# A change to a kernel

A Trainium2 kernel in raw Bass. Each change is traced through the code before it is run; then its result is given, and at the end why.

## The inputs

From the reference program:

~~~python
D_MODEL = 1024
BATCH = 1
SEQ = 256
DEPTH = 2
HEAD_DIM = 64
BLOCK_Q = 128
ROPE_THETA = 10000.0
LN_EPS = 1e-5
N_SB_HEADS = D_MODEL // (2 * HEAD_DIM)
N_DSA_HEADS = D_MODEL // (2 * HEAD_DIM)
N_IDX_HEADS = 4
IDX_DIM = 64
DSA_TOPK_MAX = 256
N_DIFF_HEADS = D_MODEL // (2 * HEAD_DIM)
DIFF_DIM = HEAD_DIM
D_FF = ((-(-8 * D_MODEL // 3)) + 255) // 256 * 256
SB_W = N_SB_HEADS * HEAD_DIM
DSA_W = N_DSA_HEADS * HEAD_DIM
EVEN_SPLITS = (SB_W, SB_W, SB_W, DSA_W, HEAD_DIM, HEAD_DIM, N_IDX_HEADS * IDX_DIM, IDX_DIM, N_IDX_HEADS)
EVEN_IN = sum(EVEN_SPLITS)
EVEN_OUT = SB_W + DSA_W
DIFF_W = N_DIFF_HEADS * 2 * DIFF_DIM
N_EVEN = (DEPTH + 1) // 2
N_ODD = DEPTH // 2
ALPHA = (2 * DEPTH) ** 0.25
BETA = (8 * DEPTH) ** -0.25
F32 = jnp.float32
DEPTH_2 = 1
N_META = 16
HGRN_HEADS = 8
HGRN_EXPAND = 128
HGRN_FDIM = HGRN_HEADS * HGRN_EXPAND
HGRN_VDIM = D_MODEL
HGRN_HEAD_V = HGRN_VDIM // HGRN_HEADS
CONV_DIM = D_MODEL
CONV_WIDTH = 3
D_FF_2 = 2816
FFN_CONV_WIDTH = 3
def setup_inputs(seed=0):
    out = dict(first_inputs(seed))
    for name, value in second_inputs(seed + 1).items():
        if name != "x":
            out[name + "_2"] = value
    return out
def setup_inputs(seed=0):
    import zlib
    import numpy as np
    out = dict(_drawn_inputs(seed))
    spreads = {}
    factors = {'lam_q1': 187.456,
     'lam_k1': 36.576,
     'lam_q2': 8.0,
     'lam_k2': 8.0,
     'subln_g': 8.0,
     'lb_param_2': 8.0,
     'attn_norm_w_2': 2.86,
     'hgrn_norm_w_2': 31.603,
     'ffn_norm_w_2': 13.736,
     'ffn_conv_b_2': 20.764,
     'final_norm_w_2': 21.499}
    for name, (base, spread) in spreads.items():
        noise = np.random.default_rng([zlib.crc32(name.encode()), seed]).standard_normal(out[name].shape)
        drawn = base * np.exp(spread * noise) if base else spread * noise
        out[name] = jnp.asarray(drawn.astype(out[name].dtype))
    for name, factor in factors.items():
        out[name] = (out[name] * factor).astype(out[name].dtype)
    return out
~~~

## The kernel

This version passes the check below. Parts that the changes do not touch are left out, as marked.

~~~python
import math
from contextlib import ExitStack
import numpy as np
import concourse.bass as bass
from concourse import mybir
F32 = mybir.dt.float32
F32R = mybir.dt.float32r
I32 = mybir.dt.int32
ALU = mybir.AluOpType
ACT = mybir.ActivationFunctionType
P = 128
D = 1024
KT = D // P
T1 = 256
META = 16
T2 = META + T1
FF = 2816
FT = FF // P
UNIT = 1024
RAW = 8
SPLIT = 4
LEAD = 3
DEPTH = 2
# ... lines 24 to 31 left out
LEVELS = (64, 32, 16, 8, 4, 2, 1)
ROUND = 1.5 * 2.0 ** 23
SEGMENTS = [
# ... lines 35 to 61 left out
START, SPLIT_UNITS = starts()
MOD_UNITS = SEGMENTS[0][1]
LATE_UNITS = 8
SECTIONS = 6 * DEPTH
SIDE = SECTIONS - 3
# ... lines 67 to 129 left out
def build(nc, weights, side_weights, xT, metaT, vecs, consts, positions, out):
    with ExitStack() as ctx:
        def sb(name, shape, dt=F32, on=ctx):
            return on.enter_context(nc.sbuf_tensor(name, shape, dt))
        def sem(name):
            return ctx.enter_context(nc.semaphore(name))
        raw = sb("raw", [P, RAW, UNIT])
        whi = sb("whi", [P, SPLIT, UNIT], F32R)
        wlo = sb("wlo", [P, SPLIT, UNIT], F32R)
        x = sb("x", [P, KT, T2])
        xa = sb("xa", [P, KT, T1])
        cst = sb("cst", [P, NCST])
        vec = sb("vec", [P, NVEC])
        mods = sb("mods", [P, 2 * 6 * KT])
        small = sb("small", [P, 96])
        affine = sb("affine", [P, 3, 4, KT])
# ... lines 146 to 154 stand in the diff
        meta_pairs = sb("meta_pairs", [META, HEADS, META])
        with ExitStack() as ffn:
            hhi = sb("hhi", [P, KT, T2], F32R, ffn)
            hlo = sb("hlo", [P, KT, T2], F32R, ffn)
            ahi = sb("ahi", [P, FT, T2], F32R, ffn)
            alo = sb("alo", [P, FT, T2], F32R, ffn)
        free_hhi = sb("free_hhi", [P, KT * T2])
        free_hlo = sb("free_hlo", [P, KT * T2])
# ... lines 163 to 180 stand in the diff
        def rec_tok(n):
            return side_conv[0:META, 0:D] if n == 0 else free_hhi[:, D * (n - 1):D * n]
        def state(n):
            return free_hlo[:, D * n:D * n + D]
# ... lines 185 to 188 left out
        load_done = [sem(f"load_done{n}") for n in range(RAW // 2)]
        acc_free = [sem(f"acc_free{n}") for n in range(4)]
        names = """hi_ready lo_ready units_done small_loaded cst_loaded x_loaded pos_loaded act_step dve_step pool_step
            csilu_ready first_used side_loaded0 side_loaded1 side_done side_used mods_done mods_ready affine_ready xa_ready x_norm h_f32 hhi_ready h_ready angles_ready trig_ready
            mean_ready d_ready sq_ready var_ready std_ready vt_mm vt_read rope_mm rope_done
# ... lines 194 to 200 left out
        S = {n: sem(n) for n in names}
        (hi_ready, lo_ready, units_done, small_loaded, cst_loaded, x_loaded, pos_loaded, act_step, dve_step, pool_step,
         csilu_ready, first_used, side_loaded0, side_loaded1, side_done, side_used, mods_done, mods_ready, affine_ready, xa_ready, x_norm, h_f32, hhi_ready, h_ready, angles_ready, trig_ready,
         mean_ready, d_ready, sq_ready, var_ready, std_ready, vt_mm, vt_read, rope_mm, rope_done,
# ... lines 205 to 218 left out
        def lin(i, m, per=8):
            return m if i is None else i * per + m
# ... lines 221 to 226 left out
            def wait(self, back=0):
                self.eng.wait_ge(self.s, lin(self.i, self.n - back, self.per))
        def each(eng, n, fn, head=0, tail=0, steps=None, per=0):
# ... lines 230 to 233 left out
            if rounds:
                first = steps.n if steps else 0
# ... lines 236 to 247 left out
        def unit_loaded(eng, i, m):
            c = (m + MOD_UNITS + (LATE_UNITS if m >= SEG["even"] else 0)) // RAW + 1
            eng.wait_ge(load_done[((m + MOD_UNITS) % RAW) // 2], lin(i, 16 * c, 16))
# ... lines 251 to 265 left out
        SEG = {name: n for name, n, _ in SEGMENTS}
# ... lines 267 to 270 left out
        def _(sp):
            sp.dma_start(vec[:, :], vecs).then_inc(small_loaded, 16)
            sp.dma_start(pos[:, :], positions.partition_broadcast(P)).then_inc(pos_loaded, 16)
            slots = RAW // 2
            def load(s, chunk):
                sp.dma_start(raw[:, 2 * s:2 * s + 2, :].rearrange("p a b -> p (a b)"), weights[chunk])\
                    .then_inc(load_done[s], 16)
# ... lines 278 to 283 left out
            for name, n, kind in SEGMENTS:
                first, split0, _ = START[name]
                chunks = min(n // 2, CHUNKS - slots - first // 2)
                def follow(i, j):
                    if kind == "mod":
                        sp.wait_ge(first_used, lin(i, (MOD_UNITS if name == "late" else 0) + 2 * j + 2))
                    else:
                        sp.wait_ge(lo_ready, lin(i, split0 + 2 * j + 2))
                    load((first // 2 + j) % slots, lin(i, first // 2 + j + slots, slots))
# ... lines 293 to 306 left out
        def _(act):
            st = Steps(act, act_step)
            A = nc.scalar.activation
            def split(i, m):
# ... lines 311 to 313 left out
                A(whi[:, m % SPLIT, :], raw[:, (m + MOD_UNITS) % RAW, :], ACT.Copy).then_inc(hi_ready, 1)
            def prime(seg):
                for m in range(LEAD):
                    split(None, START[seg][1] + m)
# ... lines 318 to 324 stand in the diff
            def copy_hi(H, t):
                for n in range(KT):
                    act.wait_ge(h_f32, 8 * H + n + 1)
                    A(hhi[:, n, 0:t], tile[:, n % 4, 0:t], ACT.Copy).then_inc(hhi_ready, 1)
            def norm(L, t, eps, deviations=True):
                view = x[:, :, T2 - t:T2]
                nc.scalar.preload_act_table_set("natural_log_exp_and_others")
                for half in range(2):
# ... lines 333 to 336 left out
                    elif L == 5:
                        for n in range(4 * half, 4 * half + 4):
                            acc_read(act, None, START["out2"][2] + n)
# ... lines 340 to 343 left out
                    sq = big[:, 0, 4 * half * t:4 * half * t + 4 * t].rearrange("p (k t) -> p k t", k=4)
# ... lines 345 to 362 left out
            act.wait_ge(small_loaded, 32)
            A(small[:, 0:KT], V("c", 0, KT), ACT.Silu).then_inc(csilu_ready, 1)
            act.wait_ge(angles_ready, 1)
            A(trig[:, 0, :], tile[:, 2, 0:T1], ACT.Sin).then_inc(trig_ready, 1)
# ... lines 367 to 374 stand in the diff
                    unit_done(act, i, m0 + j)
                    A(qkv[:, mine(i, j), 0:T1], acc[(a0 + j) % 4][:, 0:T1], ACT.Copy)\
                        .then_inc(acc_free[(a0 + j) % 4], 1)
                segment(seg, unit)
            to_qkv("even")
# ... lines 380 to 390 left out
            for h in range(HEADS):
# ... lines 392 to 394 left out
                e = lev[:, 0, 384 * (h % 2):384 * (h % 2) + 384]
# ... lines 396 to 400 left out
                if h >= 1:
                    stick_weights(h - 1)
                if h >= 3 and h % 2 == 1:
# ... lines 404 to 409 stand in the diff
                    act.wait_ge(idx_mm, 2 * qt + n + 1)
                    A(big[:, qt, 2 * n * w:2 * n * w + 2 * w], acc[2 * qt + n][:, 0:2 * w], ACT.Relu,
                      scale=0.125).then_inc(relu_done, 1)
            def softmax(t0, turns, comps, after):
                for t in range(turns + 3 * comps):
                    if t < turns:
                        w = P * ((t // comps) % 2 + 1)
                        act.wait_ge(s_masked, t0 + t + 1)
                        s = lev[:, 1, 256 * (t % 8):256 * (t % 8) + w]
                        A(s, s, ACT.Exp, bias=small[:, 16 + t % 8:17 + t % 8], scale=-1.0,
                          accum_out=small[:, 24 + t % 8:25 + t % 8]).then_inc(p_exp, 1)
                    g, r = divmod(t - 3 * comps + 1, comps)
                    if g >= 0 and r == 0 and g < 16:
# ... lines 423 to 428 left out
                        A(lev[:, 2, half], turned[g % 2][:, 0:w], ACT.Copy).then_inc(pt_ready, 1)
# ... lines 430 to 438 left out
            def ffn_tiles(seg, f, t):
                _, m0, a0 = START[seg]
# ... lines 441 to 444 left out
                def unit(i, j):
                    k = j // 2
                    if j % 2 == 0:
                        unit_done(act, i, m0 + j)
                        if k >= 2:
                            acc_read(act, i, a0 + j - 3)
                        A(side[:, k % 2, 0:t], acc[(a0 + j) % 4][:, 0:t], ACT.Silu)\
# ... lines 452 to 454 left out
                segment(seg, unit, head=4)
# ... lines 456 to 466 left out
            A(small[:, 52:54], aux[3][:, 0:2], ACT.Exp).then_inc(lam_exp, 1)
# ... lines 468 to 471 left out
            def diff_square(h):
                act.wait_ge(o_copied, h + 1)
                A(big[:, 1, 256 * h:256 * h + 256], big[:, 0, 256 * h:256 * h + 256], ACT.Square).then_inc(o_sq, 1)
# ... lines 475 to 479 left out
            for n in range(6):
# ... lines 481 to 487 left out
                if n >= 2:
                    k = n - 2
                    act.wait_ge(on_f32, k + 1)
                    A(hhi[:, 2 * k:2 * k + 2, 0:T1],
                      big[:, 0, 512 * k:512 * k + 512].rearrange("p (k t) -> p k t", k=2), ACT.Copy).then_inc(o_hi, 1)
# ... lines 493 to 501 left out
            def conv_unit(i, j):
# ... lines 503 to 506 left out
                if r == 0:
                    if k >= 2:
                        acc_read(act, i, a0c + j - 7)
                    A(side[:, k % 2, :], bank[:, 0:T2], ACT.Copy).then_inc(acc_free[(a0c + j) % 4], 1)
# ... lines 511 to 516 left out
            def gate_unit(i, j):
                k, r = divmod(j, 2)
                unit_done(act, i, m0g + j)
                if r == 0:
                    if k >= 2:
                        act.wait_ge(conv_out, 8 + k - 1)
                    A(side[:, k % 2, :], acc[(a0g + j) % 4][:, 0:T2], ACT.Sigmoid).then_inc(sig_ready, 1)
# ... lines 524 to 533 left out
            def qfv_unit(i, j):
                unit_done(act, i, m0q + j)
                b = (a0q + j) % 4
                if j < 8:
# ... lines 538 to 541 left out
                    A(side[:, j % 2, :], acc[b][:, 0:T2], ACT.Sigmoid).then_inc(sig_ready, 1)
# ... lines 543 to 546 left out
                else:
                    A(big[:, 2, (j - 16) * T2:(j - 15) * T2], acc[b][:, 0:T2], ACT.Copy).then_inc(acc_free[b], 1)
# ... lines 549 to 568 left out
            A(small[:, 80:88], G[:, :, META + P - 1], ACT.Exp).then_inc(last_exp, 1)
            for n in range(4):
                act.wait_ge(kd_mm, n + 1)
                rows = META if n < 2 else P
                A(lev[0:rows, 1, 512 * n:512 * n + 512], aux[n][0:rows, :], ACT.Copy).then_inc(kd_read, 1)
# ... lines 574 to 576 left out
            for h in range(HEADS):
                act.wait_ge(out_mm, h + 1)
                A(lev[:, 0, T2 * h:T2 * h + T2], acc[h % 4][:, 0:T2], ACT.Square).then_inc(head_sq, 1)
            for h in range(HEADS + 2):
                if h < HEADS:
# ... lines 582 to 584 left out
                    st(A(side[:, h % 2, :], aux[h % 2][:, 0:T2], ACT.Ln, bias=RMS_EPS))
                if 1 <= h <= HEADS:
                    st.wait(1 if h < HEADS else 0)
                    A(side[:, (h - 1) % 2, :], side[:, (h - 1) % 2, :], ACT.Exp, scale=-0.5).then_inc(head_std, 1)
# ... lines 589 to 591 left out
            segment("out2", lambda i, j: None)
            norm(5, T2, RMS_EPS, False)
            copy_hi(5, T2)
            _, m0f, a0f = START["ffn2"]
            def silu(i, k):
# ... lines 597 to 599 left out
                A(side[:, k % 2, :], conv[:, k % 2, :], ACT.Silu).then_inc(gate_act, 1)
# ... lines 601 to 615 left out
            segment("ffn2", ffn2_unit, head=4)
            high(None, FT - 2)
            high(None, FT - 1)
            segment("down2", lambda i, j: None)
            norm(6, T1, RMS_EPS, False)
        @block.vector
        def _(dve):
            st = Steps(dve, dve_step)
            v = nc.vector
            def split(i, m):
                dve.wait_ge(hi_ready, lin(i, m + 1))
                v.tensor_tensor(wlo[:, m % SPLIT, :], raw[:, (m + MOD_UNITS) % RAW, :], whi[:, m % SPLIT, :].bitcast(F32),
                                ALU.subtract).then_inc(lo_ready, 1)
            def prime(seg):
                for m in range(LEAD):
                    split(None, START[seg][1] + m)
# ... lines 632 to 638 stand in the diff
                    fn(i, j)
                each(dve, SEG[seg], unit, max(head, 4 if m0 == 0 else 0), LEAD if seg in ("even", "down2") else 0, steps, per)
            def low(dst, src, high):
                return v.tensor_tensor(dst, src, high.bitcast(F32), ALU.subtract)
            def add_mods(group, sections, parts):
                dve.wait_ge(mods_done, sections)
                for n, (a, b, one) in enumerate(parts):
                    bias = V("b_mod", a, b - a)
                    ins = v.scalar_tensor_tensor(mods[:, a:b], aux[3][:, a:b], float(one), bias, ALU.add, ALU.add)
                    if n == len(parts) - 1:
                        ins.then_inc(mods_ready, 1)
                dve.wait_ge(mods_ready, group)
# ... lines 651 to 660 left out
            MODULATION = {0: (0, 0), 1: (0, 3), 2: (1, 0), 3: (1, 3)}
            def modulate(H, n):
                layer, s = MODULATION[H]
                v.tensor_scalar(tile[:, n % 4, 0:T1], x[:, n, META:T2], M(layer, s + 1, n), M(layer, s, n),
                                ALU.mult, ALU.add).then_inc(h_f32, 1)
# ... lines 666 to 671 left out
            def prepare_affine(L):
                layer, s_ = MODULATION[L + 1]
                scale, shift = M(layer, s_ + 1, 0, 8), M(layer, s_, 0, 8)
# ... lines 675 to 677 left out
                v.tensor_tensor(affine[:, L, 1, :], affine[:, L, 1, :], shift, ALU.add).then_inc(affine_ready, 1)
# ... lines 679 to 707 left out
            st(v.tensor_scalar(turns, ang, 1.0 / (2 * math.pi), ROUND, ALU.mult, ALU.add))
            st.wait()
            st(v.tensor_scalar(turns, turns, -ROUND, None, ALU.add))
            for part in TWO_PI:
                st.wait()
                st(v.scalar_tensor_tensor(ang, turns, -part, ang, ALU.mult, ALU.add))
# ... lines 714 to 719 left out
            v.tensor_scalar(tile[:, 2, 0:T1], tile[:, 2, 0:T1], -1.0, math.pi / 2, ALU.mult, ALU.add)\
                .then_inc(angles_ready, 1)
            st(v.tensor_tensor(small[:, 72:80], V("lb", 0, KT), V("lb", KT, KT), ALU.max))
            st.wait()
            v.tensor_tensor(small[:, 56:64], V("lb", 0, KT), small[:, 72:80], ALU.subtract)
            v.tensor_tensor(small[:, 64:72], V("lb", KT, KT), small[:, 72:80], ALU.subtract).then_inc(lb_diff, 1)
            dve.wait_ge(lb_exp, 1)
            st(v.tensor_tensor(small[:, 72:80], small[:, 56:64], small[:, 64:72], ALU.add))
            st.wait()
            st(v.reciprocal(small[:, 72:80], small[:, 72:80]))
            st.wait()
            st(v.tensor_tensor(small[:, 56:64], small[:, 56:64], small[:, 72:80], ALU.mult))
            st.wait()
            st(v.tensor_scalar(small[:, 64:72], small[:, 56:64], -1.0, 1.0, ALU.mult, ALU.add))
            st(v.tensor_scalar(small[:, 48:49], V("subln_g"), 1.0 - LAMBDA_INIT, None, ALU.mult))
# ... lines 735 to 738 left out
            st(v.memset(mod_sums[0], 0.0))
            st(v.memset(mod_sums[1], 0.0))
            dve.wait_ge(csilu_ready, 1)
            st.wait()
            for u in range(MOD_UNITS):
                if u % 2 == 0:
                    dve.wait_ge(load_done[(u % RAW) // 2], 16 * (u // RAW + 1))
                if u >= 1:
                    dve.wait_ge(first_used, u)
# ... lines 748 to 773 stand in the diff
                    t_ = qkv[:, tr, 0:T1]
                    src = acc[r_ % 4][:, 256:512] if doubled else t_
                    a, b = big[:, 2, 512 * (r_ % 2):512 * (r_ % 2) + 256], big[:, 2, 512 * (r_ % 2) + 256:512 * (r_ % 2) + 512]
                    st(v.tensor_tensor(a, src, trig[:, 0, :], ALU.mult))
                    st(v.tensor_tensor(b, acc[r_ % 4][:, 0:256], trig[:, 1, :], ALU.mult))
# ... lines 779 to 784 stand in the diff
                    dve.wait_ge(sb_mm, h - 1)
                v.scalar_tensor_tensor(stick_w[h % 2], acc[h % 3][:, 0:384], 0.0,
                                       C("past_neg", 384), ALU.min, ALU.add).then_inc(xmin_done, 1)
            def out_low(g, n):
                dve.wait_ge(o_hi, g + 1)
                low(hlo[:, g, 0:T1], aux[n % 2][:, 0:T1], hhi[:, g, 0:T1]).then_inc(o_done, 1)
            for h in range(HEADS):
                dve.wait_ge(abs_done, h + 1)
                if h >= 2:
                    dve.wait_ge(tri_done, h - 1)
                s_ = side_conv[:, 384 * (h % 2):384 * (h % 2) + 384]
# ... lines 796 to 801 stand in the diff
                st.wait()
                v.tensor_tensor(s_, s_, C("past", 384), ALU.mult).then_inc(sp_ready, 1)
                if h >= 3 and h % 2 == 1:
# ... lines 805 to 810 stand in the diff
                st(v.tensor_scalar(small[:, 32 + 4 * qt:36 + 4 * qt], wi, 0.5, None, ALU.mult))
            st.wait()
            for n in range(4):
                for qt in range(2):
                    w = P * (qt + 1)
                    dve.wait_ge(relu_done, 2 * qt + n % 2 + 1)
                    sc = lev[:, 0, 256 * qt:256 * qt + w]
                    at_ = (2 * (n % 2) + n // 2) * w
                    rl = big[:, qt, at_:at_ + w]
                    wi = small[:, 32 + 4 * qt + n:33 + 4 * qt + n]
                    if n == 0:
                        st(v.tensor_scalar(sc, rl, wi, None, ALU.mult))
                    else:
                        st.wait(1)
                        st(v.scalar_tensor_tensor(sc, rl, wi, sc, ALU.mult, ALU.add))
            scores = [lev[:, 0, 256 * qt:256 * qt + P * (qt + 1)] for qt in range(2)]
            masks = [C("causal", P * (qt + 1), at=P * (1 - qt)) for qt in range(2)]
            for qt in range(2):
                st.wait(1)
                st(v.tensor_tensor(scores[qt], scores[qt], masks[qt], ALU.add))
            for n in range(TOPK // 8):
                for qt in range(2):
                    st.wait(1)
                    st(v.max(small[:, 40:48] if qt == 0 else small[:, 80:88], scores[qt]))
                for qt in range(2):
                    st.wait(1)
                    best = small[:, 40:48] if qt == 0 else small[:, 80:88]
# ... lines 838 to 841 left out
            for qt in range(2):
                st.wait(1)
                st(v.tensor_tensor(scores[qt], scores[qt], masks[qt], ALU.add))
            st.wait()
            def softmax(t0, turns, comps, mask, after):
                def scale(t):
                    dve.wait_ge(p_exp, t0 + t + 1)
                    inv = small[:, 32 + t % 8:33 + t % 8]
                    st(v.reciprocal(inv, small[:, 24 + t % 8:25 + t % 8]))
                    st.wait()
                    w = P * ((t // comps) % 2 + 1)
                    s = lev[:, 1, 256 * (t % 8):256 * (t % 8) + w]
# ... lines 854 to 857 left out
                    else:
                        st(v.tensor_tensor(inv, inv, small[:, 54:55], ALU.mult))
                        st.wait()
                        first = lev[:, 1, 256 * ((t - 1) % 8):256 * ((t - 1) % 8) + w]
                        v.scalar_tensor_tensor(first, s, inv, first, ALU.mult, ALU.add).then_inc(p_ready, 1)
                base = 0 if comps == 1 else 16
                for t in range(turns + 3 * comps + 1):
                    if t < turns:
# ... lines 866 to 869 left out
                        v.tensor_tensor_reduce(lev[:, 1, 256 * (t % 8):256 * (t % 8) + w], acc[t % 3][:, 0:w],
                                               mask((t // comps) % 2), -0.125, 3e38, ALU.add, ALU.min,
                                               small[:, 16 + t % 8:17 + t % 8]).then_inc(s_masked, 1)
# ... lines 873 to 875 left out
            dve.wait_ge(side_done, 3)
# ... lines 877 to 882 left out
            def residual_wide(seg, L, gate):
                _, m0, a0 = START[seg]
                def unit(i, j):
                    unit_done(dve, i, m0 + j)
                    bank = acc[(a0 + j) % 4]
                    if gate is not None:
                        v.scalar_tensor_tensor(x[:, j, META:T2], bank[:, 0:T1], M(*gate, j), xa[:, j, :],
                                               ALU.mult, ALU.add).then_inc(acc_free[(a0 + j) % 4], 1)
# ... lines 891 to 896 left out
            def residual_deep(seg, L, gate, base):
# ... lines 898 to 901 left out
                for n in range(KT):
# ... lines 903 to 907 left out
                    if gate is not None:
                        v.scalar_tensor_tensor(x[:, n, META:T2], bank[:, 0:T1], M(*gate, n), xa[:, n, :],
                                               ALU.mult, ALU.add).then_inc(y_read, 1)
                    else:
                        v.tensor_tensor(x[:, n, META:T2], bank[:, META:T2], x[:, n, META:T2], ALU.add)\
                            .then_inc(y_read, 1)
            def ffn_tiles(seg, f):
                _, m0, a0 = START[seg]
# ... lines 916 to 919 left out
                def unit(i, j):
# ... lines 921 to 924 left out
                    else:
                        unit_done(dve, i, m0 + j)
# ... lines 927 to 929 left out
                        v.tensor_tensor(tile[:, k % 4, 0:T1], side[:, k % 2, 0:T1], acc[(a0 + j) % 4][:, 0:T1],
                                        ALU.mult).then_inc(acc_free[(a0 + j) % 4], 1)
                segment(seg, unit, head=4)
                low_part(None, FT - 2)
                low_part(None, FT - 1)
            add_mods(2, 6, [(16, 24, 1), (24, 32, 0), (32, 48, 1)])
            prepare_affine(0)
            residual_wide("out0", 0, (0, 2))
            normalize(0)
            ffn_tiles("ffn0", 0)
            add_mods(3, 8, [(48, 56, 0), (56, 64, 1)])
# ... lines 941 to 943 left out
            def rope_tile(i, j):
                t = j - 3
                if i is None and not 0 <= t < 16:
# ... lines 947 to 949 left out
                a, b = (big[:, 2, 512 * (t % 2) + c:512 * (t % 2) + c + 256] for c in (0, 256))
                st(v.tensor_tensor(a, t_, trig[:, 0, :], ALU.mult))
                st(v.tensor_tensor(b, aux[t % 4][:, 0:256], trig[:, 1, :], ALU.mult))
# ... lines 953 to 959 stand in the diff
            dve.wait_ge(lam_exp, 1)
            st(v.tensor_tensor(small[:, 54:55], small[:, 53:54], small[:, 52:53], ALU.subtract))
            st.wait()
            st(v.tensor_scalar(small[:, 54:55], small[:, 54:55], -LAMBDA_INIT, None, ALU.add))
            st.wait()
            def diff_copy(h):
                dve.wait_ge(pv_mm, 16 + 2 * h + 2)
                v.tensor_copy(big[:, 0, 256 * h:256 * h + 256], aux[h % 2][:, 0:T1]).then_inc(o_copied, 1)
            def diff_out(t):
                h, r = divmod(t - 9, 4)
                if r == 0 and 0 <= h < 7:
                    diff_copy(h)
            softmax(16, 32, 2, lambda qt: masks[qt], diff_out)
            diff_copy(7)
            for n in range(4):
                part = slice(512 * n, 512 * n + 512)
                dve.wait_ge(ms_std, n + 1)
                v.scalar_tensor_tensor(big[:, 0, part], big[:, 0, part], small[:, 48:49], big[:, 2, part],
                                       ALU.mult, ALU.mult).then_inc(on_f32, 1)
            for n in range(4):
                dve.wait_ge(o_hi, 8 + n + 1)
                low(hlo[:, 2 * n:2 * n + 2, 0:T1], big[:, 0, 512 * n:512 * n + 512].rearrange("p (k t) -> p k t", k=2),
# ... lines 982 to 987 stand in the diff
            def rms(L, H, w):
                dve.wait_ge(std_ready, L + 1)
                h_tiles(H, T2, lambda n: v.scalar_tensor_tensor(
                    tile[:, n % 4, :], x[:, n, :], V(w, n), rstd[:, :], ALU.mult, ALU.mult).then_inc(h_f32, 1))
            rms(4, 4, "attn_w")
            _, m0c, a0c = START["conv"]
            YB, GA, VT = (big[:, n, :].rearrange("p (k t) -> p k t", k=KT) for n in range(3))
            Q, K, G = (qkv[:, 8 * n:8 * n + 8, :] for n in range(3))
            def convolve(src, dst, w, bias):
                if bias is None:
                    st(v.tensor_scalar(dst, src[:, 2:2 + T2], w(2), None, ALU.mult))
                else:
                    st(v.tensor_scalar(dst, src[:, 2:2 + T2], w(2), bias, ALU.mult, ALU.add))
                st.wait()
                st(v.scalar_tensor_tensor(dst, src[:, 1:1 + T2], w(1), dst, ALU.mult, ALU.add))
                st.wait()
                return v.scalar_tensor_tensor(dst, src[:, 0:T2], w(0), dst, ALU.mult, ALU.add)
            def conv_unit(i, j):
# ... lines 1006 to 1009 left out
                if r == 1:
                    unit_done(dve, i, m0c + j)
                    acc_read(dve, i, a0c + j - 1)
                    v.tensor_tensor(padded[:, k % 2, 2:2 + T2], side[:, k % 2, :], bank[:, 0:T2], ALU.mult)\
# ... lines 1014 to 1016 left out
                    st(convolve(padded[:, k % 2, :], conv[:, k % 2, :],
                                lambda tap: vec[:, at(kk, wcol + KT * tap)], None))
                if r == 2:
                    unit_done(dve, i, m0c + j)
                    st.wait()
                    v.tensor_tensor(conv[:, k % 2, :], conv[:, k % 2, :], bank[:, 0:T2], ALU.mult)\
                        .then_inc(acc_free[b], 1)
                if r == 3:
                    acc_read(dve, i, a0c + j - 1)
                    acc_read(dve, i, a0c + j)
                    v.tensor_tensor(YB[:, kk, :], conv[:, k % 2, :], tile[:, k % 2, :], ALU.mult)\
                        .then_inc(conv_out, 1)
            dve.wait_ge(pads_ready, 1)
            segment("conv", conv_unit, head=8, steps=st, per=6)
            _, m0g, a0g = START["gates"]
# ... lines 1032 to 1046 left out
            def distances(n):
                b = LEVELS[n]
                g, m = level_blocks(n, G), level_blocks(n, level_tiles(n))
                first, second, end = (Ellipsis, slice(0, b)), (Ellipsis, slice(b, 2 * b)), (Ellipsis, slice(b - 1, b))
# ... lines 1051 to 1054 left out
            def qfv_unit(i, j):
                b = (a0q + j) % 4
                if j < 8:
                    unit_done(dve, i, m0q + j)
                    dve.wait_ge(sig_ready, 8 + j + 1)
                    v.tensor_tensor(Q[:, j, :], side[:, j % 2, :], acc[b][:, 0:T2], ALU.mult).then_inc(acc_free[b], 1)
                elif j < 16:
                    k = j - 8
                    acc_read(dve, i, a0q + j)
                    v.tensor_scalar(G[:, k, :], tile[:, j % 2, :], small[:, 64 + k:65 + k], small[:, 56 + k:57 + k],
                                    ALU.mult, ALU.add).then_inc(f_ready, 1)
                    dve.wait_ge(f_ready, k + 1)
                    v.tensor_scalar(K[:, k, :], G[:, k, :], -1.0, 1.0, ALU.mult, ALU.add).then_inc(k_ready, 1)
# ... lines 1068 to 1143 left out
            for h in range(HEADS + 3):
                if h < HEADS:
# ... lines 1146 to 1148 left out
                    v.tensor_tensor(conv[:, h % 2, :], VT[:, h, :], side[:, h % 2, :], ALU.mult).then_inc(head_scaled, 1)
# ... lines 1150 to 1197 left out
        def _(pe):
# ... lines 1199 to 1204 left out
            def wide(seg, t, ready=None, before=0, tiles=1, ahead=None, head=1):
                _, m0, a0 = START[seg]
# ... lines 1207 to 1220 left out
            def deep(seg, f, t):
                _, m0, a_end = START[seg]
# ... lines 1223 to 1236 left out
            def mod_section(s_):
                if s_ < 3:
                    pe.wait_ge(first_used, KT * (s_ + 1))
                else:
                    pe.wait_ge(side_done, s_ - 2)
                for k in range(KT):
                    q = KT * s_ + k
                    ins = mm(aux[3][:, q:q + 1], mod_sums[s_][:, P * k:P * k + P], C("ones", 1), start=True, stop=True)
                ins.then_inc(mods_done, 1)
            def stats(L, t, between=None, deviations=True):
                view = x[:, :, T2 - t:T2]
                if deviations:
                    for n in range(KT):
                        if L in NORM_WIDE:
                            acc_read(pe, None, START[NORM_WIDE[L]][2] + n)
                        else:
                            pe.wait_ge(y_read, 8 * NORM_DEEP[L] + n + 1)
                        ins = mm(aux[0][:, 0:t], C("mean"), view[:, n, :], start=n == 0, stop=n == KT - 1)
                    ins.then_inc(mean_ready, 1)
                if between:
                    between()
                for half in range(2):
                    pe.wait_ge(sq_ready, 2 * L + half + 1)
                    for n in range(4 * half, 4 * half + 4):
                        ins = mm(aux[1][:, 0:t], C("mean"), big[:, 0, n * t:n * t + t], start=n == 0, stop=n == KT - 1)
                ins.then_inc(var_ready, 1)
# ... lines 1263 to 1278 left out
            def rope(items, base):
                for r, (tr, doubled) in enumerate(items):
                    if r >= 4:
                        pe.wait_ge(rope_done, base + r - 3)
# ... lines 1283 to 1298 left out
            def suffix_sums(h):
                pe.wait_ge(sp_ready, h + 1)
                s_ = side_conv[:, 384 * (h % 2):384 * (h % 2) + 384]
                o = acc[h % 3]
                mm(o[:, 0:T1], C("tri"), s_[:, 0:T1], start=False, stop=False, skip_group_check=True)
                mm(o[:, P:T1], C("neg8"), s_[:, T1:384], start=False, stop=False, skip_group_check=True)
                mm(o[:, T1:384], C("tri"), s_[:, T1:384], start=False, stop=True, skip_group_check=True)\
# ... lines 1306 to 1314 left out
                mm(o[:, P:T1], even_tok(1)[:, 64 * h:64 * h + 64], w[:, T1:384], start=False, stop=True,
                   skip_group_check=True).then_inc(sb_mm, 1)
            pe.wait_ge(rope_done, 8)
            pe.wait_ge(vt_read, 3)
# ... lines 1319 to 1326 stand in the diff
                if h >= 1:
                    stick_sum(h - 1)
            stick_sum(HEADS - 1)
            pe.wait_ge(xmin_done, 8)
# ... lines 1331 to 1338 left out
            def softmax(t0, turns, comps, q_k, values, out_bank):
# ... lines 1340 to 1347 left out
                def turn(g):
# ... lines 1349 to 1352 left out
                    for s_ in range(g % 2 + 1):
                        ins = nc.tensor.transpose(turned[g % 2][:, P * s_:P * s_ + P],
                                                  lev[:, 1, 256 * (t % 8) + P * s_:256 * (t % 8) + P * s_ + P], C("ident"))
                    ins.then_inc(tp_mm, 1)
                def weigh(g):
# ... lines 1358 to 1360 left out
                    for s_ in range(n):
                        ins = mm(o, values(g, s_), lev[:, 2, 256 * (g % 2) + P * s_:256 * (g % 2) + P * s_ + P],
                                 start=s_ == 0, stop=s_ == n - 1)
# ... lines 1364 to 1376 left out
                return qkv[p0:p0 + 64, 12 + h // 2, :], qkv[p0:p0 + 64, 16, :]
            def sparse_out(g):
                h, qt = divmod(g, 2)
                if qt == 0 and h % 2 == 0:
# ... lines 1381 to 1386 stand in the diff
            wide("out0", T1, o_done)
            stats(0, T1)
            wide("ffn0", T1, h_ready, 8)
            mod_section(6)
            mod_section(7)
            pe.wait_ge(mods_ready, 3)
            deep("down0", 0, T1)
            stats(1, T1)
            def turn_tile(i, j):
                t = j - 2
                if i is None and not 0 <= t < 16:
                    return
                acc_read(pe, i, START["odd"][2] + t)
                pe.wait_ge(rope_done, lin(i, 8 + t - 3))
# ... lines 1401 to 1407 stand in the diff
            mm(aux[3][:, 0:2], C("ones", rows=64), small[0:64, 50:52], start=True, stop=True).then_inc(lam_sum, 1)
            for a in range(START["odd"][2] + 20, START["odd"][2] + 24):
                acc_read(pe, None, a)
# ... lines 1411 to 1423 left out
            softmax(16, 32, 2, diff_qk, lambda g, s_: diff_tok(s_)[:, P * (g // 2):P * (g // 2) + P], diff_out)
            pe.wait_ge(s_masked, 48)
            for n in range(4):
                pe.wait_ge(o_sq, 2 * n + 2)
# ... lines 1428 to 1434 stand in the diff
            stats(4, T2, None, False)
            wide("conv", T2, h_ready, 32)
            wide("gates", T2)
            wide("qfv", T2)
            VT = big[:, 2, :].rearrange("p (k t) -> p k t", k=KT)
            a0q = START["qfv"][2]
# ... lines 1441 to 1530 left out
        def _(pool):
# ... lines 1532 to 1535 left out
            def sum_section(e, last_chunk):
                total = mod_sums[3 + e]
                for k in range(KT):
# ... lines 1539 to 1549 left out
                    else:
                        ins.then_inc(side_done, 1)
                    if k % 2 == 1 and chunk + 2 <= last_chunk:
                        if k < KT - 1:
                            used.wait()
                        else:
                            pool.wait_ge(side_done, e + 1)
# ... lines 1557 to 1563 left out
            pool.wait_ge(first_used, MOD_UNITS - 2)
# ... lines 1565 to 1569 left out
            nc.gpsimd.tensor_scalar(xa[:, :, :], x[:, :, META:T2], ALPHA, 0.0, ALU.mult, ALU.add).then_inc(xa_ready, 1)
            pool.wait_ge(o_done, 8)
            pool.wait_ge(side_done, 3)
# ... lines 1573 to 1579 left out
            pool.wait_ge(side_done, 6)
# ... lines 1581 to 1590 left out
            for n in range(len(LEVELS)):
                pool.wait_ge(decay_ready, n + 1)
                m, k_ = level_blocks(n, level_tiles(n)), level_blocks(n, qkv[:, 8:16, :])
                first = (Ellipsis, slice(0, LEVELS[n]))
                nc.gpsimd.tensor_tensor(m[first], m[first], k_[first], ALU.mult).then_inc(level_k, 1)
# ... lines 1596 to 1605 left out
def kernel(**inputs):
# ... lines 1607 to 1612 left out
    even = np.concatenate([w_even, np.zeros((D, 20 * P - w_even.shape[1]), np.float32)], 1)
# ... lines 1614 to 1661 left out
~~~

## The check

Each version is built for the chip and then run in the instruction-level simulator with its race detector on. The run must end, and the outputs must be finite and agree with the reference within bounds. A version can fail by a data race, a semaphore race, a deadlock, NaN or inf, wrong values, a read of memory that it has not written, or a refusal by the build. The simulator fills memory that was never written with NaN and refuses most reads of bytes that still belong to an earlier tile. The race detector takes semaphore waits and drains, with what follows from them, as order. Queue order serves between TensorE's matmuls and transposes, except in the row-tile case below; on another engine it does not order a compute instruction's write after an earlier compute instruction's read, whatever the distance. It also counts as data races, when nothing orders them, two engines on one PSUM bank and 32-partition quadrant, reads included; two matmuls from different row tiles of one tiling mode into one bank and quadrant; and two Pool instructions in which different Q7 cores both read or both write the same 16 partitions, the cores being counted from each operand's start partition. A wait on an engine's compute instruction covers its earlier compute instructions. Most reads of SBUF or PSUM bytes last written under another tensor's name are refused, padding included.

## Change 1, to the kernel above

~~~diff
--- before.py
+++ after.py
@@ -146,9 +146,9 @@
         pos = sb("pos", [P, T1], I32)
         trig = sb("trig", [P, 2, T1])
         tile = sb("tile", [P, 4, T2])
-        pairs_of = sb("side_conv", [P, 4, T2])
-        side = pairs_of[:, 0:2, :]
-        conv = pairs_of[:, 2:4, :]
+        beside = sb("side_conv", [P, 4, T2])
+        side = beside[:, 0:2, :]
+        conv = beside[:, 2:4, :]
         padded = sb("padded", [P, 2, 2 + T2])
         std = sb("std", [P, T2])
         rstd = sb("rstd", [P, T2])
@@ -163,18 +163,18 @@
         qkv = sb("qkv", [P, 24, T2])
         big = sb("big", [P, 3, KT * T2])
         lev = sb("lev", [P, 3, KT * T2])
+        side_conv = beside[:, :, :].rearrange("p k t -> p (k t)")
         def flat4(a):
             return qkv[:, a:a + 4, :].rearrange("p k t -> p (k t)")[:, 0:D]
         mod_sums = [
             flat4(0), flat4(4),
-            big[:, 0, 0:D], big[:, 1, 0:D], flat4(20), lev[:, 0, 1088:1088 + D],
+            big[:, 2, 0:D], big[:, 1, 0:D], flat4(20), lev[:, 0, 1088:1088 + D],
             lev[:, 0, 0:D], lev[:, 0, 1088:1088 + D],
-            big[:, 2, 1088:1088 + D], lev[:, 0, 0:D], lev[:, 0, 1088:1088 + D], big[:, 1, 0:D],
+            big[:, 2, 1088:1088 + D], lev[:, 0, 0:D], lev[:, 0, 1088:1088 + D], side_conv[:, 0:D],
         ]
         mod_ring = [lev[:, 1, 0:2 * D], lev[:, 2, 0:2 * D]]
         def even_tok(n):
             return big[:, n, 1088:1600]
-        side_conv = pairs_of[:, :, :].rearrange("p k t -> p (k t)")
         stick_w = [big[:, n, 1600:1984] for n in range(2)]
         def diff_tok(n):
             return free_hlo[:, D * n:D * n + D]
@@ -318,7 +318,7 @@
             def segment(seg, fn, head=0, steps=None, per=0):
                 m0 = START[seg][1]
                 def unit(i, j):
-                    if i is not None or m0 + j + LEAD < SPLIT_UNITS:
+                    if i is not None or m0 + j + LEAD < (SEG["even"] if seg == "even" else SPLIT_UNITS):
                         split(i, m0 + j + LEAD)
                     fn(i, j)
                 each(act, SEG[seg], unit, max(head, 4 if m0 == 0 else 0), LEAD if seg in ("even", "down2") else 0, steps, per)
@@ -367,8 +367,8 @@
             A(trig[:, 1, :], tile[:, 3, 0:T1], ACT.Sin).then_inc(trig_ready, 1)
             act.wait_ge(lb_diff, 1)
             A(small[:, 56:72], small[:, 56:72], ACT.Exp).then_inc(lb_exp, 1)
+            prime("even")
             copy_hi(0, T1)
-            prime("even")
             def to_qkv(seg):
                 _, m0, a0 = START[seg]
                 def unit(i, j):
@@ -404,6 +404,7 @@
                     stick_out(h // 2 - 1)
             stick_weights(HEADS - 1)
             stick_out(3)
+            prime("out0")
             for qt in range(2):
                 w = P * (qt + 1)
                 for n in range(2):
@@ -632,7 +633,7 @@
             def segment(seg, fn, head=0, steps=None, per=0):
                 m0 = START[seg][1]
                 def unit(i, j):
-                    if i is not None or m0 + j + LEAD < SPLIT_UNITS:
+                    if i is not None or m0 + j + LEAD < (SEG["even"] if seg == "even" else SPLIT_UNITS):
                         if m0 + j + LEAD >= SPLIT:
                             dve.wait_ge(units_done, lin(i, m0 + j + LEAD - SPLIT + 1))
                         split(i, m0 + j + LEAD)
@@ -748,26 +749,21 @@
                 total = mod_sums[u // KT]
                 v.scalar_tensor_tensor(total, raw[:, u % RAW, :], small[:, u % KT:u % KT + 1], total,
                                        ALU.mult, ALU.add).then_inc(first_used, 1)
+            prime("even")
             add_mods(1, 2, [(0, 8, 0), (8, 16, 1)])
             dve.wait_ge(x_loaded, 32)
             dve.wait_ge(trig_ready, 2)
             h_tiles(0, T1, lambda n: modulate(0, n))
-            prime("even")
             nothing = lambda i, j: None
-            def late_sum(i, j):
-                if i is None and j == SEG["even"] - LEAD - 1:
-                    first = START["late"][0]
-                    st(v.memset(mod_sums[2], 0.0))
-                    st.wait()
-                    for k in range(KT):
-                        u = first + k
-                        if k % 2 == 0:
-                            dve.wait_ge(load_done[(u % RAW) // 2], 16 * (u // RAW + 1))
-                        if k >= 1:
-                            dve.wait_ge(first_used, MOD_UNITS + k)
-                        v.scalar_tensor_tensor(mod_sums[2], raw[:, u % RAW, :], small[:, k:k + 1], mod_sums[2],
-                                               ALU.mult, ALU.add).then_inc(first_used, 1)
-            segment("even", late_sum)
+            def late_sum(k):
+                u = START["late"][0] + k
+                if k % 2 == 0:
+                    dve.wait_ge(load_done[(u % RAW) // 2], 16 * (u // RAW + 1))
+                if k >= 1:
+                    dve.wait_ge(first_used, MOD_UNITS + k)
+                v.scalar_tensor_tensor(mod_sums[2], raw[:, u % RAW, :], small[:, k:k + 1], mod_sums[2],
+                                       ALU.mult, ALU.add).then_inc(first_used, 1)
+            segment("even", nothing)
             def rope(items, base):
                 for r_, (tr, doubled) in enumerate(items):
                     dve.wait_ge(rope_mm, base + r_ + 1)
@@ -779,6 +775,9 @@
                     st.wait()
                     v.tensor_tensor(t_, a, b, ALU.add).then_inc(rope_done, 1)
             rope(EVEN_ROPE, 0)
+            dve.wait_ge(rope_done, 8)
+            st(v.memset(mod_sums[2], 0.0))
+            st.wait()
             def stick_exponents(h):
                 dve.wait_ge(tri_done, h + 1)
                 if h >= 2:
@@ -796,6 +795,7 @@
                 st(v.tensor_scalar(s_, acc[h % 3][:, 0:384], 0.125, 0.0, ALU.mult, ALU.max))
                 if h >= 1:
                     stick_exponents(h - 1)
+                late_sum(h)
                 dve.wait_ge(soft_done, h + 1)
                 st.wait()
                 st(v.tensor_tensor(s_, s_, lev[:, 0, 384 * (h % 2):384 * (h % 2) + 384], ALU.add))
@@ -805,6 +805,7 @@
                     out_low(h // 2 - 1, h // 2 - 1)
             stick_exponents(HEADS - 1)
             out_low(3, 3)
+            prime("out0")
             dve.wait_ge(vt_read, 3)
             for qt in range(2):
                 wi = even_tok(2)[:, 256 + 128 * qt + 64:256 + 128 * qt + 68]
@@ -953,7 +954,7 @@
                 st.wait()
                 v.tensor_tensor(t_, a, b, ALU.add).then_inc(rope_done, 1)
             segment("odd", rope_tile, head=3, steps=st, per=16)
-            add_mods(4, 12, [(64, 72, 1), (72, 80, 0), (80, 96, 1)])
+            add_mods(4, 11, [(64, 72, 1), (72, 80, 0), (80, 88, 1)])
             prepare_affine(2)
             v.tensor_tensor(small[0:64, 50:52], vec[0:64, VEC["lam"]:VEC["lam"] + 4:2],
                             vec[0:64, VEC["lam"] + 1:VEC["lam"] + 4:2], ALU.mult).then_inc(lam_prod, 1)
@@ -982,6 +983,7 @@
                     hhi[:, 2 * n:2 * n + 2, 0:T1]).then_inc(o_done, 1)
             residual_wide("out1", 2, (1, 2))
             normalize(2)
+            add_mods(5, 12, [(88, 96, 1)])
             ffn_tiles("ffn1", 1)
             residual_deep("down1", 3, (1, 5), 1)
             normalize(3, last=True)
@@ -1319,8 +1321,8 @@
             logits(0)
             logits(1)
             for h in range(HEADS):
-                if h in (3, 5, 7):
-                    mod_section(2 + (h - 3) // 2)
+                if h in (4, 6):
+                    mod_section(1 + h // 2)
                 suffix_sums(h)
                 if h + 2 < HEADS:
                     logits(h + 2)
@@ -1381,6 +1383,7 @@
                     pe.wait_ge(o_done, 4 + h // 2 - 1)
                 p0 = 64 * (h % 2)
                 return aux[(h // 2) % 2][p0:p0 + 64, P * qt:P * qt + P]
+            mod_section(2)
             mod_section(5)
             pe.wait_ge(relu_done, 4)
             softmax(0, 16, 1, sparse_qk, lambda g, s_: even_tok(2)[:, P * s_ + 64:P * s_ + P], sparse_out)
@@ -1401,7 +1404,7 @@
                 mm(aux[t % 4][:, 0:256], C("rot"), qkv[:, mine(i, t), 0:T1], start=True, stop=True).then_inc(rope_mm, 1)
             wide("odd", T1, h_ready, 16, ahead=turn_tile, head=2)
             pe.wait_ge(rope_done, 24)
-            for s_ in range(8, SECTIONS):
+            for s_ in range(8, SECTIONS - 1):
                 mod_section(s_)
             pe.wait_ge(mods_ready, 4)
             pe.wait_ge(lam_prod, 1)
@@ -1428,7 +1431,7 @@
                 mm(acc[n][:, :], C("mean_v"), big[:, 1, 512 * n:512 * n + 512], start=True, stop=True)\
                     .then_inc(ms_mm, 1)
             wide("out1", T1, o_done, 8, 2)
-            stats(2, T1)
+            stats(2, T1, lambda: mod_section(11))
             wide("ffn1", T1, h_ready, 24)
             deep("down1", 1, T1)
             stats(3, T1)
~~~

### Trace

1. Hunks, in order.
- `pairs_of` becomes `beside`; the tensor name stays "side_conv".
- `side_conv` is defined earlier. `mod_sums[2]` moves from `big[:, 0, 0:D]` to `big[:, 2, 0:D]`. `mod_sums[11]` moves from `big[:, 1, 0:D]` to `side_conv[:, 0:D]`.
- ACT `segment`: the "even" segment stops splitting at `SEG["even"]`. `prime("even")` precedes `copy_hi`, and `prime("out0")` follows `stick_out(3)`.
- DVE gets the same segment bound and the same primes. `late_sum` becomes one unit per head, with its memset after rope.
- `add_mods(4, 11, ...)` drops columns 88:96, and a new `add_mods(5, 12, ...)` follows `normalize(2)`.
- PE: sections 3 and 4 run at h = 4 and 6, section 2 runs before section 5, the odd loop covers 8 to 10, and section 11 runs inside `stats(2)`.
- No hunk touches Pool or SP.

2. Is the `side_conv` view still legal and large enough? Each partition holds 4 * 272 = 1088 floats and the view takes 1024. The definition stands before `mod_sums`, so the name exists. The bytes belong to one tensor under one name, so the view itself is sound.

3. Do the splits stay in step?
- For "even", units with m + 3 below `SEG["even"]` are split, after prime gives 0, 1, 2. Unit 0 splits 3, and the last split is `SEG["even"]` - 1. `each` keeps a tail of LEAD = 3 units outside any rolled loop, so a looped trip cannot split beyond it.
- `prime("out0")` adds the next three. Segment out0 then begins with m0 + 3, so no unit is split twice or missed.
- DVE `prime` has no `units_done` wait. `out_low(3, 3)` just before it waits `o_hi` 4, which stands behind stick outputs that PE issues after all even matmuls, so the wlo slots are free.
- On ACT, `stick_out(3)` has a left-out body, but it precedes the same o_hi increment and reads PE's stick result. That closes the whi slots too.

4. Can the late units block loading? SP refills late slots on `first_used` at MOD_UNITS + 2j + 2. DVE performs the eight sums at h = 0..7, all before its `prime("out0")`. Sum k waits `first_used` MOD_UNITS + k, which the previous sum supplies. ACT primes out0 after its stick loop, whose progress needs only DVE's stick steps. No cycle appears here.

5. Is `big[:, 2, 0:D]` free for section 2? Even rope writes a and b at columns 0:1024. The memset follows `dve.wait_ge(rope_done, 8)`, whose last increment is the add that reads them, and that wait covers the earlier DVE work. `even_tok(2)` lies at 1088:1600, disjoint. Relu writes only planes 0 and 1. PE's `mod_section(2)` waits `first_used` 8 * 3 = 24, all eight late sums.

The next writer is the odd rope, after `add_mods(2, 6, ...)` has waited six sections. The order 0, 1, 3, 4, 2, 5 reaches six with section 5, so 2 is included. This move closes.

6. Are the modulation columns ready for their readers? `prepare_affine(2)` uses M(1,3) and M(1,4), columns 72:88, written by group 4. out1's gate M(1,2) is 64:72, ready since group 3 and 4. down1's gate M(1,5) is 88:96, written by group 5 before `ffn_tiles("ffn1", 1)`. PE issues section 11 in `stats(2)` after mean matmuls, before waiting `sq_ready`. DVE reaches the new wait after `normalize(2)`, so PE does not depend on it. No deadlock follows.

7. The removed join: who waited for Pool's last section? Section s_ >= 3 does `pe.wait_ge(side_done, s_ - 2)`, so section 11 needs `side_done` 9. Before, `for s_ in range(8, SECTIONS)` reached 11 prior to `pe.wait_ge(mods_ready, 4)`, and DVE's `add_mods(4, 12, ...)` inherited that. Now the loop ends at 10, which needs `side_done` 8 only. Group 4 waits `mods_done` 11, so neither PE nor DVE knows that Pool's e = 8 is finished when the diff softmax begins.

8. What does e = 8 still touch? The weights pass through `mod_ring = [lev[:, 1, 0:2 * D], lev[:, 2, 0:2 * D]]`, two units per chunk, four chunks per section. Section 11 is chunks 32 to 35. By parity, 32 and 34 go to one plane and 33 and 35 to the other. Pool reads them after the eighth `side_done` increment, and DMAs fill them.

9. Who writes those planes next? In `softmax(16, 32, 2, ...)` on DVE, turn 0 writes `lev[:, 1, 0:256]` through `tensor_tensor_reduce`, turn 1 writes 256:512, and turn 7 writes up to 2048, the full ring width. ACT writes Exp in place there, and `lev[:, 2, half]` receives the turned weights. These are the very bytes of both ring halves.

10. Is there another join?
- DVE between `add_mods(4, 11, ...)` and the softmax waits `lam_exp` 1 and its own steps. `lam_exp` follows PE's `lam_sum`, which follows `mods_ready` 4 and `lam_prod`; nothing there names `side_done` 9.
- The explicit `dve.wait_ge(side_done, 3)` stands before the sparse softmax and covers e = 0..2.
- PE lines 1411 to 1423, the DVE lines inside softmax (866 to 869) and Pool's section calls are left out. An unseen wait on Pool could close this; none is printed.
- Pool as a separate engine needs a semaphore wait to be ordered with DVE, and queue order on DVE says nothing about it.

11. Does the new target `side_conv` conflict as well? ffn0's ACT Silu writes `side[:, k % 2, 0:t]` and DVE reads it. The old target in plane 1 needed no wait for that. Section 9 reuses section 6's `lev[:, 0, 0:D]`, so Pool should already trail `mod_section(6)`, issued after ffn0's matmuls. That does not cover DVE's last reads of `side`; the Pool wait itself is left out, so this stays a possible second race.

12. Section 11 writes column 88:96 of aux[3] in `stats(2)`. `lam_sum` used only 0:2 there, and its read by ACT is done before. `stats` uses aux[0] and aux[1], so the bank is not shared with them. DVE reads it after `mods_done` 12.

13. Weighing: the split, late-sum and column changes close. The strongest fault is the lost `side_done` 9 join: Pool's reads and the DMA fills of `mod_ring` for section 11 against softmax writes of `lev[:, 1]` and `lev[:, 2]`. The values might survive if Pool is early, but a race detector would report the pair regardless of timing. The `side_conv` overlap with ffn0 ranks behind it. The forecast is a data race, with the unseen lines as the remaining doubt.

Verdict before the run: it fails with a data race (chance of passing: 27 in 100).

### Result

The version failed with a data race.

~~~text
RaceCondition: Single-core race (core 0)
WRITE(lev) without proper synchronization with prior op READ(lev) which is Pool instruction #187, but this WRITE is only synchronized with Pool instructions through #167.
Prior Instruction I-12055 :  PL TensorTensor wait:S[side_used]>=120 out=[dt.float32@side_conv_set:[[1088, 128], [1, 1024]]] in=[dt.float32@side_conv_set:[[1088, 128], [1, 1024]], dt.float32@lev_set+2176:[[6528, 128], [1, 1024]]] op=AluOpType.add  update:S[side_used]++1
Current Instruction I-3860 : DVE TENSOR_TENSOR_REDUCE_ADD_MIN wait:S[s_mm]>=17 out=[dt.float32@lev_set+2176:[[6528, 128], [1, 128]], dt.float32@small_set+16:[[96, 128], [1, 1]]] in=[dt.float32@acc0_set:[[512, 128], [1, 128]], dt.float32@cst_set+2049:[[3473, 128], [1, 128]], 300000000000000000000000000000000000000, -0.125] isa_opcode=174 verify=True op_name=TENSOR_TENSOR_REDUCE_ADD_MIN rd1_en=True subdim=0 shape=CustomDveShape.TTSS imm2=0.0 row=1 perf_max=0 stateful=False 
~~~

## Trying a fix

Steps 7 to 10 found this fault. I-12055 is a section-11 read of `lev` plane 1 (offset 2176), and I-3860, at `s_mm` 17, is turn 0 of the second softmax. DVE knows Pool through #167, not #187. DVE needs `side_done` 9 before that softmax; ACT's plane writes follow through `s_masked`.

~~~diff
--- before.py
+++ after.py
@@ -971,4 +971,5 @@
                 if r == 0 and 0 <= h < 7:
                     diff_copy(h)
+            dve.wait_ge(side_done, 9)
             softmax(16, 32, 2, lambda qt: masks[qt], diff_out)
             diff_copy(7)
~~~

The ninth `side_done` increment ends Pool's last section, so the wait covers every Pool read of both ring planes and the fills Pool waited for. The original made DVE wait for it indirectly before this softmax, so a deadlock is unlikely. `side_conv` against ffn0 had likely been exercised when the message came. The remaining risk is the unrun stretch: section 11 inside `stats(2)`, its bank `aux[3]`, and ffn1's reuse of `side`, which PE order should cover. Chance of passing: 85 in 100.

The patched version passed the check.

The pass confirms that a DVE wait for Pool's last section suffices. It does not test the relocated sums or the `side_conv` target separately, and the patched version was not run on a chip. The patch cures the fault: the ring's readers finish before the first overwrite. It gives up any overlap of those Pool sums with DVE's part of the second softmax, while section 11's matmuls stay in `stats(2)`. That the fills are covered rests on left-out Pool waits.

## Why change 1 failed

The deciding rule is the check's: an access on one engine is ordered after another engine's only through semaphore waits and drains, with what follows from them. The Trainium skill's architecture page agrees that engines are independent and that unsynchronised access to the same memory is a real hazard.

Before the change, `mod_section(11)` stood in the odd loop. Its `side_done` wait reached DVE through `add_mods(4, 12, ...)` and so protected the ring too. A late Pool would sum logits in place of weights and spoil the last modulation columns, so a chip can be harmed; not run.

The trace in hindsight. The forecast was right. Steps 7 to 9 decided it: the missing `side_done` 9 and the reuse of `mod_ring`.

Step 9 is false in "turn 0 writes `lev[:, 1, 0:256]`". With comps = 2, w is 128, so it writes 0:128, as the message shows. "turn 1 writes 256:512" is false too: it writes 256:384.

In step 9, "the very bytes of both ring halves" claims too much: the printed uses of plane 2 cover only 0:512.

Step 6 is false in "ready since group 3 and 4": `add_mods(3, 8, ...)` writes 48:64, and columns 64:72 are written by group 4 alone. Step 4 is false in "needs only DVE's stick steps": by step 3, ACT's `stick_out` also reads PE's stick result.

Step 10 left open an unseen wait in left-out lines, and the message settles that none covers this Pool read. The second race of step 11 rested on Pool waits left out. The patched version keeps that target and was not faulted there.

To carry over. When a consumer such as `mod_section(11)` is moved later, list every buffer whose reuse its semaphore wait protected, staging rings included, and find for each a wait that still stands before the next writer.
